# A change to a kernel

A Trainium2 kernel in Tile. Each change is traced through the code before it is run; then its result is given, and at the end why.

## The inputs

From the reference program:

~~~python
D_MODEL = 1024
BATCH = 1
SEQ = 1024
DEPTH = 1
MEM_LEN = 256
N_HEADS_MLA = 8
QK_NOPE_DIM = 64
QK_ROPE_DIM = 32
QK_HEAD_DIM = QK_NOPE_DIM + QK_ROPE_DIM
V_HEAD_DIM = 64
Q_LORA_RANK = 3 * D_MODEL // 8
KV_LORA_RANK = D_MODEL // 4
MLA_WIDTH = N_HEADS_MLA * V_HEAD_DIM
CONV_WIDTH = D_MODEL // 2
CONV_K = 3
N_HEADS_MEM = 4
MEM_HEAD_DIM = 128
MEM_WIDTH = N_HEADS_MEM * MEM_HEAD_DIM
N_BRANCH = 3
ROPE_BASE = 10000.0
Q_BLOCK = 128
EPS = 1e-6
IN_SIZES = (Q_LORA_RANK, KV_LORA_RANK, QK_ROPE_DIM,
            CONV_WIDTH, CONV_WIDTH, CONV_WIDTH,
            MEM_WIDTH,
            MLA_WIDTH, CONV_WIDTH, MEM_WIDTH,
            N_BRANCH * D_MODEL)
IN_WIDTH = sum(IN_SIZES)
kernel_name = 'hybrid_mla_shortconv_memxattn_encoder'
_drawn_inputs = setup_inputs
def setup_inputs(seed: int = 0) -> dict:
    key = jax.random.key(seed)
    ks = jax.random.split(key, 24)
    def nrm(k, shape, scale):
        return jax.random.normal(k, shape, jnp.float32) * scale
    def gain(k, shape):
        return 1.0 + 0.1 * jax.random.normal(k, shape, jnp.float32)
    x = nrm(ks[0], (BATCH, SEQ, D_MODEL), 1.0)
    mem = nrm(ks[1], (BATCH, MEM_LEN, D_MODEL), 1.0)
    offset = jax.random.randint(ks[2], (BATCH, 1), 0, 1024, dtype=jnp.int32)
    positions = jnp.arange(SEQ, dtype=jnp.int32)[None, :] + offset
    return {
        'x': x,
        'mem': mem,
        'positions': positions,
        'norm_g': gain(ks[3], (DEPTH, D_MODEL)),
        'w_in': nrm(ks[4], (DEPTH, D_MODEL, IN_WIDTH), D_MODEL ** -0.5),
        'b_gate': nrm(ks[5], (DEPTH, N_BRANCH * D_MODEL), 0.1),
        'q_norm_g': gain(ks[6], (DEPTH, Q_LORA_RANK)),
        'w_uq': nrm(ks[7], (DEPTH, Q_LORA_RANK, N_HEADS_MLA * QK_HEAD_DIM), Q_LORA_RANK ** -0.5),
        'kv_norm_g': gain(ks[8], (DEPTH, KV_LORA_RANK)),
        'w_ukv': nrm(ks[9], (DEPTH, KV_LORA_RANK, N_HEADS_MLA * (QK_NOPE_DIM + V_HEAD_DIM)), KV_LORA_RANK ** -0.5),
        'q_head_g': gain(ks[10], (DEPTH, QK_HEAD_DIM)),
        'k_head_g': gain(ks[11], (DEPTH, QK_HEAD_DIM)),
        'conv_w': nrm(ks[12], (DEPTH, CONV_K, CONV_WIDTH), CONV_K ** -0.5),
        'conv_b': nrm(ks[13], (DEPTH, CONV_WIDTH), 0.1),
        'mem_norm_g': gain(ks[14], (DEPTH, D_MODEL)),
        'w_mkv': nrm(ks[15], (DEPTH, D_MODEL, 2 * MEM_WIDTH), D_MODEL ** -0.5),
        'mem_q_g': gain(ks[16], (DEPTH, MEM_HEAD_DIM)),
        'mem_k_g': gain(ks[17], (DEPTH, MEM_HEAD_DIM)),
        'w_br_attn': nrm(ks[18], (DEPTH, MLA_WIDTH, D_MODEL), MLA_WIDTH ** -0.5),
        'w_br_conv': nrm(ks[19], (DEPTH, CONV_WIDTH, D_MODEL), CONV_WIDTH ** -0.5),
        'w_br_mem': nrm(ks[20], (DEPTH, MEM_WIDTH, D_MODEL), MEM_WIDTH ** -0.5),
        'w_out': nrm(ks[21], (DEPTH, D_MODEL, D_MODEL), D_MODEL ** -0.5),
    }
def setup_inputs(seed=0):
    import zlib
    import numpy as np
    out = dict(_drawn_inputs(seed))
    spreads = {}
    factors = {'b_gate': 4.716,
     'q_norm_g': 8.0,
     'kv_norm_g': 8.0,
     'q_head_g': 8.0,
     'k_head_g': 8.0,
     'mem_norm_g': 8.0,
     'mem_q_g': 8.0,
     'mem_k_g': 8.0,
     'conv_b': 6.672}
    for name, (base, spread) in spreads.items():
        noise = np.random.default_rng([zlib.crc32(name.encode()), seed]).standard_normal(out[name].shape)
        drawn = base * np.exp(spread * noise) if base else spread * noise
        out[name] = __import__('jax').numpy.asarray(drawn.astype(out[name].dtype))
    for name, factor in factors.items():
        out[name] = (out[name] * factor).astype(out[name].dtype)
    return out
~~~

## The kernel

This version passes the check below. Parts that the changes do not touch are left out, as marked.

~~~python
from contextlib import ExitStack
import numpy as np
import concourse.bass as bass
import concourse.tile as tile
from concourse import mybir
from concourse.masks import make_identity
F32 = mybir.dt.float32
F32R = mybir.dt.float32r
I32 = mybir.dt.int32
U16 = mybir.dt.uint16
AF = mybir.ActivationFunctionType
ALU = mybir.AluOpType
AX = mybir.AxisListType
PSUM = bass.MemoryType.PSUM
P = 128
SEQ = [(0,0),(1,0),(2,0),(0,1),(1,1),(3,0),(2,1)]
RB = (2,8,14)
XB = 4
WE = "VPVPVPVP"
PULLS = [0,12,24,24,24,24,24,48,96]
S = 1024
D = 1024
TB = S // P
KT = D // P
M = 256
H = 8
DN, DR, DH, DV = 64, 32, 96, 64
QL, KL = 384, 256
HM, DM = 4, 128
EPS = 1e-6
MAGIC = 12582912.0
NB = 256
def _turn_parts():
    from fractions import Fraction
    two_pi = Fraction("6.28318530717958647692528676655900576839433879875021164194988918461563281257241799725606965068")
    rest = 1 / two_pi
    parts = []
    for i in range(5):
        unit = Fraction(1, 2 ** (14 + 12 * i))
        q = rest / unit
        n = q.numerator // q.denominator
        parts.append(float(n * unit))
        rest -= n * unit
    return parts
def _halves(t, x):
    t = t.bitcast(U16)
    if len(t.shape) == 2:
        return t.rearrange("p (c h) -> p h c", h=2)[:, x]
    return t.rearrange("p a (c h) -> p h a c", h=2)[:, x]
def step(gen, n=10 ** 9):
    for _, _ in zip(range(n), gen):
        pass
class K:
    def __init__(self, tc, a):
        self.tc = tc
        self.nc = tc.nc
        self.a = a
    def split(self, raw, hi, lo, eng="P", eng_lo=None):
        nc = self.nc
        eng_lo = eng_lo or eng
        if eng == "P":
            nc.gpsimd.tensor_scalar(out=hi, in0=raw, scalar1=1.0, scalar2=1.0, op0=ALU.mult, op1=ALU.mult)
        elif eng == "A":
            nc.scalar.copy(hi, raw)
        else:
            nc.vector.tensor_copy(hi, raw)
        e = nc.gpsimd if eng_lo == "P" else nc.vector
        e.tensor_tensor(out=lo, in0=raw, in1=hi.bitcast(F32), op=ALU.subtract)
    def planes(self, src, pl, plt):
        n = pl.shape[-1]
        for x in range(2):
            self.nc.vector.tensor_copy(pl[:, x], _halves(src, x))
            self.nc.sync.dma_start_transpose(plt[:, x], pl[:, x])
    def words(self, out, plt):
        for x in range(2):
            self.nc.scalar.copy(_halves(out, x), plt[:, x])
    def evac(self, ps, hi, lo, scale=None):
        nc = self.nc
        if scale is None:
            nc.scalar.copy(hi, ps)
            nc.vector.tensor_tensor(out=lo, in0=ps, in1=hi.bitcast(F32), op=ALU.subtract)
        else:
            nc.scalar.activation(out=hi, in_=ps, func=AF.Copy, scale=scale)
            nc.vector.scalar_tensor_tensor(out=lo, in0=ps, scalar=scale, in1=hi.bitcast(F32), op0=ALU.mult, op1=ALU.subtract)
    def rstd(self, out, ssq, n):
        nc = self.nc
        k = ssq.shape[-1]
        nc.vector.tensor_scalar(out=out, in0=ssq, scalar1=1.0 / n, scalar2=EPS, op0=ALU.mult, op1=ALU.add)
        nc.gpsimd.tensor_tensor(out=out, in0=out, in1=self.nhalf[:, :k], op=ALU.pow)
    def mm3(self, out, lh, ll, rh, rl, f, e):
        mm = self.nc.tensor.matmul
        mm(out, lh, rh, start=f, stop=False)
        mm(out, lh, rl, start=False, stop=False)
        mm(out, ll, rh, start=False, stop=e)
    def pool(self, st, name, bufs=1, side="left", **k):
        return st.enter_context(self.tc.tile_pool(name=name, bufs=bufs, side=side, reuse_waits="tile", **k))
    def psum(self, st, name):
        return st.enter_context(self.tc.tile_pool(name=name, bufs=1, space=PSUM, reuse_waits="tile"))
    def run(self):
        tc, nc, a = self.tc, self.nc, self.a
        with ExitStack() as st:
            const = self.pool(st, "const")
            dram = st.enter_context(tc.tile_pool(name="dram", bufs=1, space=bass.MemoryType.DRAM))
            self.const = const
            self.ident = const.tile([P, P], F32, name="ident")
            make_identity(nc, self.ident)
            self.nhalf = const.tile([P, 8], F32, name="nhalf")
            nc.gpsimd.memset(self.nhalf, -0.5)
            nc.scalar.activation(out=const.tile([P, 8], F32, name="warm"), in_=self.nhalf, func=AF.Sin)
            sm = self.small = const.tile([P, 132], F32, name="small")
# ... lines 111 to 114 left out
            d["r"] = dram.tile([8, P, 3, S], F32, name="d_r")
            for n in ("ga", "gm"):
                d[n] = dram.tile([P, 4, S], F32, name="d_" + n)
            for n in ("oc", "om", "oa"):
                for x in "hl":
                    d[n + x] = dram.tile([P, 4, S], F32, name="d_%s%s" % (n, x))
            for n in "qk":
                d[n] = dram.tile([H, DH, 2, S], F32, name="d_" + n)
            d["v"] = dram.tile([P, TB, H, 2 * DV], F32, name="d_v")
            self.st = st
            self.s_o = st.enter_context(ExitStack())
            with ExitStack() as s2:
                sh = st.enter_context(ExitStack())
                hp = self.pool(sh, "hT")
                self.hh = hp.tile([P, KT, S], F32R, name="hh")
                self.hl = hp.tile([P, KT, S], F32R, name="hl")
# ... lines 131 to 133 left out
    def rope_tables(self, pool, pos, big, big2):
        nc, a, v = self.nc, self.a, self.nc.vector
        sh = [P, TB, 16]
        self.tabs = pool.tile([P, 2, 2, TB, 2, 16], F32, name="tabs")
        inv = self.small[:, 52:68]
        gr = self.small[:, 68:132].rearrange("p (i d) -> p i d", d=DR)
        gs = pool.tile([P, 2, DR], F32, name="gs")
        v.tensor_scalar_mul(gs[:, :, :16], gr[:, :, 16:], -1.0)
        v.tensor_copy(gs[:, :, 16:], gr[:, :, :16])
        posf = pool.tile([P, TB], F32, name="posf")
        v.tensor_copy(posf, pos)
        ang, t = (big2[:, i * 128:(i + 1) * 128].rearrange("p (t c) -> p t c", c=16) for i in range(2))
        hl, n2, f2 = (big[:, i * 256:(i + 1) * 256].rearrange("p (a t c) -> p a t c", a=2, c=16) for i in range(3))
        hi, lo = hl[:, 0], hl[:, 1]
# ... lines 148 to 159 left out
        h_, n_, f_ = flat(hl), flat(n2), flat(f2)
# ... lines 161 to 192 left out
        for i in range(2):
            for j, (tr, g) in enumerate(((cs, gr), (sn, gs))):
                v.tensor_tensor(out=self.tabs[:, i, j], in0=tr.unsqueeze(2).broadcast_to([P, TB, 2, 16]),
                                in1=g[:, i].rearrange("p (a b) -> p a b", a=2).unsqueeze(1).broadcast_to([P, TB, 2, 16]), op=ALU.mult)
                yield
    def phase1(self, sr):
        tc, nc, a, d = self.tc, self.nc, self.a, self.d
        v, gp = nc.vector, nc.gpsimd
        with ExitStack() as st:
            wk = self.pool(st, "wk0")
            sl = st.enter_context(ExitStack())
            wlp = self.pool(sl, "wlat", side="right")
            xp = self.pool(sl, "xp", side="right")
            s_ps = sl.enter_context(ExitStack())
            ps = self.psum(s_ps, "ps0")
            man = sl.enter_context(ExitStack())
            man.enter_context(tc.manual_schedule(engines={mybir.EngineType.PE}))
            gl = wk.tile([P, QL + KL], F32, name="gl")
            wh = wlp.tile([P, KT, 672], F32R, name="wh")
            wl = wlp.tile([P, KT, 672], F32R, name="wl")
            X, HN, LT, KN, QN = {}, {}, {}, {}, {}
            def load_x(tb):
                x = xp.tile([P, D], F32, name="raw", bufs=XB)
                nc.sync.dma_start(x, a["x"][tb * P:(tb + 1) * P, :])
                xt = xp.tile([P, KT, P], F32, name="raw", bufs=XB)
                nc.sync.dma_start(xt, a["xt"][tb])
                X[tb] = x, xt
            def stA1(tb):
                x = X[tb][0]
                st1 = wk.tile([P, 2], F32, name="st1", bufs=3)
                nc.scalar.activation(out=x, in_=x, func=AF.Square, accum_out=st1[:, 0:1])
                self.rstd(st1[:, 1:2], st1[:, 0:1], D)
                rb = ps.tile([P, 4, P], F32, name="tr", bufs=2)[:, 0, :]
                nc.tensor.transpose(rb, st1[:, 1:2].broadcast_to([P, P]), self.ident)
                X[tb] += rb,
            def stA(tb, n=2):
                ts = slice(tb * P, (tb + 1) * P)
                if len(X[tb]) == 2:
                    stA1(tb)
                _, xt, rb = X.pop(tb)
                for g in range(n):
                    ks = range(g * KT // n, (g + 1) * KT // n)
                    c = slice(ks[0], ks[-1] + 1)
                    for kt in ks:
                        v.scalar_tensor_tensor(out=xt[:, kt, :], in0=xt[:, kt, :], scalar=self.gc[:, kt:kt + 1], in1=rb, op0=ALU.mult, op1=ALU.mult)
                    self.split(xt[:, c], self.hh[:, c, ts], self.hl[:, c, ts], "A", "V")
            def stB(*tbs, rb={}):
                acc = {}
                for tb in tbs:
                    t = [ps.tile([P, 512], F32, name=n, bufs=3) for n in ("pq", "pk")]
                    acc[tb] = t[0][:, :QL], t[1][:, :KL + DR]
                seq = [(kt, tb) for kt in range(KT) for tb in tbs]
                if len(tbs) == 2:
                    seq = [(k, t) for k, t in SEQ] + [(k, t) for k, t in seq if (k, t) not in SEQ]
                for i, (kt, tb) in enumerate(seq):
                        if i in rb:
                            rb[i]()
                        pq, pk = acc[tb]
                        ts = slice(tb * P, (tb + 1) * P)
                        h_, l_ = self.hh[:, kt, ts], self.hl[:, kt, ts]
                        f, e = kt == 0, kt == KT - 1
                        for lhs, w, s_, e_ in ((h_, wh, f, False), (h_, wl, False, False), (l_, wh, False, e)):
                            nc.tensor.matmul(pq, lhs, w[:, kt, :QL], start=s_, stop=e_)
                            nc.tensor.matmul(pk, lhs, w[:, kt, QL:], start=s_, stop=e_)
                for tb in tbs:
                    finB(tb, *acc[tb])
            def finB(tb, pq, pk):
                kro = wk.tile([P, 4, DR], F32, name="kro", bufs=TB)
                kp = kro[:, 0, :]
                nc.scalar.copy(kp, pk[:, KL:])
                s = wk.tile([P, 5], F32, name="st2", bufs=TB)
                ls = wk.tile([P, QL + KL], F32, name="ls", bufs=TB - 1)
                nc.scalar.activation(out=ls[:, :QL], in_=pq, func=AF.Square, scale=QL ** -0.5, accum_out=s[:, 0:1])
                nc.scalar.activation(out=ls[:, QL:], in_=pk[:, :KL], func=AF.Square, scale=KL ** -0.5, accum_out=s[:, 1:2])
                nc.scalar.activation(out=kro[:, 1, :], in_=kp, func=AF.Square, accum_out=s[:, 4:5])
                self.rstd(s[:, 2:4], s[:, 0:2], 1.0)
                v.scalar_tensor_tensor(out=ls[:, :QL], in0=pq, scalar=s[:, 2:3], in1=gl[:, :QL], op0=ALU.mult, op1=ALU.mult)
                v.scalar_tensor_tensor(out=ls[:, QL:], in0=pk[:, :KL], scalar=s[:, 3:4], in1=gl[:, QL:], op0=ALU.mult, op1=ALU.mult)
                HN[tb] = (ls, kro, s[:, 4:5])
            def stC(tb):
                ls = HN[tb][0]
                hi = wk.tile([P, 5, P], F32R, name="lath")
                lo = wk.tile([P, 5, P], F32R, name="latl")
                for c0, n in ((0, 3), (3, 2)):
                    tr = ps.tile([P, 4, P], F32, name="tr", bufs=2)
                    for j in range(n):
                        nc.tensor.transpose(tr[:, j, :], ls[:, (c0 + j) * P:(c0 + j + 1) * P], self.ident)
                    self.evac(tr[:, :n, :], hi[:, c0:c0 + n, :], lo[:, c0:c0 + n, :])
                LT[tb] = (hi, lo)
            def stD(tb):
                hi, lo = LT.pop(tb)
                _, kro, spe = HN.pop(tb)
                kp = kro[:, 0, :]
                tabs = self.tabs
                v.tensor_tensor(out=kro[:, 1, :], in0=kp, in1=tabs[:, 1, 0, tb].rearrange("p a b -> p (a b)"), op=ALU.mult)
                v.tensor_tensor(out=kro[:, 2, :16], in0=kp[:, 16:], in1=tabs[:, 1, 1, tb, 0, :], op=ALU.mult)
                v.tensor_tensor(out=kro[:, 2, 16:], in0=kp[:, :16], in1=tabs[:, 1, 1, tb, 1, :], op=ALU.mult)
                v.tensor_tensor(out=kro[:, 3, :], in0=kro[:, 1, :], in1=kro[:, 2, :], op=ALU.add)
                pv = ps.tile([P, 4, 2, DV], F32, name="mm", bufs=4)
                for k in range(2):
                    self.mm3(pv, hi[:, 3 + k, :], lo[:, 3 + k, :], wkh[:, k, 512:], wkl[:, k, 512:], k == 0, k == 1)
                vst = wd.tile([P, 4, 4, DV], F32R, name="vst")
                self.evac(pv, vst[:, :, 0:4:3, :], vst[:, :, 1:3, :])
                nc.sync.dma_start(d["v"][:, tb].rearrange("p h c -> p (h c)"), vst.rearrange("p a b c -> p (a b c)").bitcast(F32))
                pk = ps.tile([P, H, DN], F32, name="mm", bufs=4)
                for k in range(2):
                    self.mm3(pk, hi[:, 3 + k, :], lo[:, 3 + k, :], wkh[:, k, :512], wkl[:, k, :512], k == 0, k == 1)
                kn = KN[tb] = wd.tile([P, H, DH], F32, name="kn")
                sq = wd.tile([P, H, DN], F32, name="sq")
                nc.scalar.activation(out=sq, in_=pk, func=AF.Square)
                s = wd.tile([P, 2 * H], F32, name="kst", bufs=2)
                v.tensor_reduce(out=s[:, :H], in_=sq, axis=AX.X, op=ALU.add)
                v.tensor_scalar_add(s[:, :H], s[:, :H], spe)
                self.rstd(s[:, H:], s[:, :H], DH)
                v.tensor_tensor(out=kn[:, :, :DN], in0=pk, in1=s[:, H:].unsqueeze(2).broadcast_to([P, H, DN]), op=ALU.mult)
                v.tensor_tensor(out=kn[:, :, DN:], in0=kro[:, 3, :].unsqueeze(1).broadcast_to([P, H, DR]),
                                 in1=s[:, H:].unsqueeze(2).broadcast_to([P, H, DR]), op=ALU.mult)
                qn = QN[tb] = wd.tile([P, H, DH], F32, name="qn")
                s = wd.tile([P, 2 * H], F32, name="qst", bufs=2)
                pqs = []
                for g in range(2):
                    pq = ps.tile([P, 4, DH], F32, name="mm", bufs=4)
                    pqs.append(pq)
                    for k in range(3):
                        self.mm3(pq, hi[:, k, :], lo[:, k, :], wqh[:, k, g * 384:(g + 1) * 384], wql[:, k, g * 384:(g + 1) * 384], k == 0, k == 2)
                    hs = slice(4 * g, 4 * g + 4)
                    sq = wd.tile([P, H, DN], F32, name="sq").rearrange("p a b -> p (a b)")[:, :4 * DH].rearrange("p (a b) -> p a b", b=DH)
                    nc.scalar.activation(out=sq, in_=pq, func=AF.Square)
                    rs = slice(H + 4 * g, H + 4 * g + 4)
                    v.tensor_reduce(out=s[:, hs], in_=sq, axis=AX.X, op=ALU.add)
                    self.rstd(s[:, rs], s[:, hs], DH)
                    v.tensor_tensor(out=qn[:, hs, :], in0=pq, in1=s[:, rs].unsqueeze(2).broadcast_to([P, 4, DH]), op=ALU.mult)
                rb = wd.tile([P, H, DR], F32, name="rb")
                tab = lambda i, j: self.tabs[:, 0, i, tb, j, :].unsqueeze(1).broadcast_to([P, H, 16])
                gp.tensor_tensor(out=rb[:, :, :16], in0=qn[:, :, DN + 16:], in1=tab(1, 0), op=ALU.mult)
                gp.tensor_tensor(out=rb[:, :, 16:], in0=qn[:, :, DN:DN + 16], in1=tab(1, 1), op=ALU.mult)
                gp.tensor_tensor(out=qn[:, :, DN:], in0=qn[:, :, DN:],
                                 in1=self.tabs[:, 0, 0, tb].rearrange("p a b -> p (a b)").unsqueeze(1).broadcast_to([P, H, DR]), op=ALU.mult)
                gp.tensor_tensor(out=qn[:, :, DN:], in0=qn[:, :, DN:], in1=rb, op=ALU.add)
            def stE(tb):
                for N, n in ((KN, "k"), (QN, "q")):
                    src, pl = N[tb], self.pl[n]
                    t = N[tb] = wd.tile([P, 2, H, P], U16, name="plt", bufs=1)
                    for x in range(2):
                        v.tensor_copy(pl[:, x, :, :DH], _halves(src, x))
                        nc.sync.dma_start_transpose(t[:, x], pl[:, x].rearrange("p a b -> p (a b)"))
            def stF(tb):
                ts = slice(tb * P, (tb + 1) * P)
                for src, dst, i in ((KN.pop(tb), d["k"], 1), (QN.pop(tb), d["q"], 0)):
                    for g in range(2):
                        hs = slice(4 * g, 4 * g + 4)
                        w = wd.tile([DH, 4, P], F32, name="pw", bufs=2)
                        for x in range(2):
                            nc.scalar.copy(_halves(w, x), src[:DH, x, hs])
                        t = wd.tile([DH, 4, 2, P], F32R, name="qkt", bufs=2)
                        self.evac(w, t[:, :, 0, :], t[:, :, 1, :], self.hg[:, i:i + 1])
                        for x in range(2):
                            nc.sync.dma_start(dst[4 * g:4 * g + 4, :, x, ts].rearrange("h d s -> d h s"), t[:, :, x, :].bitcast(F32))
            s_stg = st.enter_context(ExitStack())
            stg = self.pool(s_stg, "stg")
            def load_w(kt):
                raw = stg.tile([P, 672], F32, name="sw", bufs=KT)
                nc.sync.dma_start(raw, a["w_lat"][:, kt, :])
                return raw
            warm = ps.tile([P, 4, P], F32, name="tr", bufs=2)
            for i in range(24):
                nc.tensor.transpose(warm[:, i % 4, :], self.ident, self.ident)
            load_x(0)
            pos = wk.tile([P, TB], I32, name="pos")
            nc.sync.dma_start(pos, a["positions"])
            nc.sync.dma_start(self.small, a["small"])
            raws = [load_w(kt) for kt in range(2)]
            load_x(1)
            raws += [load_w(kt) for kt in range(2, KT)]
            nc.sync.dma_start(gl, a["lat_g"].partition_broadcast(P))
            load_x(2)
            rope = self.rope_tables(wk, pos, stg.tile([P, 768], F32, name="rope1"), stg.tile([P, 256], F32, name="rope2"))
            stA(0)
            for kt in range(KT):
                self.split(raws[kt], wh[:, kt, :], wl[:, kt, :], "A", WE[kt])
            load_x(3)
            stB(0, 1, rb={RB[0]: lambda: stA(1), RB[1]: lambda: stA(2), RB[2]: lambda: stA(3)})
            for t in range(2, TB):
                if t + 2 < TB:
                    load_x(t + 2)
                    stB(t, rb={4: lambda: stA(t + 2)})
                else:
                    stB(t)
                if t == 2:
                    step(rope)
                    s_stg.close()
                    wp = self.pool(st, "wu")
                    wkh = wp.tile([P, 2, 1024], F32R, name="wkh")
                    wkl = wp.tile([P, 2, 1024], F32R, name="wkl")
                    wqh = wp.tile([P, 3, 768], F32R, name="wuqh")
                    wql = wp.tile([P, 3, 768], F32R, name="wuql")
                    up = [(a["w_ukv"], wkh, wkl, k) for k in range(2)] + [(a["w_uq"], wqh, wql, k) for k in range(3)]
                if t >= TB - 5 + 0 and up:
                    src, h_, l_, k = up.pop(0)
                    n = src.shape[-1]
                    raw = xp.tile([P, D], F32, name="raw", bufs=XB)
                    nc.sync.dma_start(raw[:, :n], src[:, k])
                    self.split(raw[:, :n], h_[:, k], l_[:, k], "A", "P")
                if t == TB - 2:
                    stC(0)
# ... lines 398 to 405 left out
            self.mm = lambda hf: ps.tile([P, 512], F32, name="fm", bufs=2)
            wd = self.pool(st, "wk1")
            self.pl = {n: wd.tile([P, 2, H, P], U16, name="pl" + n) for n in "kq"}
            for pl in self.pl.values():
                gp.memset(pl[:, :, :, DH:], 0)
            for t in range(TB):
# ... lines 412 to 414 left out
                stE(t)
                if t:
                    stF(t - 1)
                self.pull(PULLS[t])
            stF(TB - 1)
            self.pull(PULLS[TB])
    def dense(self, items):
        nc = self.nc
        raws, ws = {}, {}
        def load(i):
            if i < len(items) and i not in raws:
                raws[i] = items[i].get("raw") or self.wp.tile([P, 1024], F32, name="wraw", bufs=2)
                nc.sync.dma_start(raws[i], items[i]["src"])
        def split(i):
            if i < len(items):
                dst = items[i].get("dst")
                if dst is None:
                    dst = [self.wp.tile([P, 1024], F32R, name=n, bufs=2) for n in ("whi", "wlo")]
                load(i)
                self.split(raws[i], dst[0], dst[1], *items[i].get("eng", "P"))
                ws[i] = dst
        load(0)
# ... lines 437 to 447 left out
    def feat(self, fin):
        def body(wh, wl):
            mm = self.nc.tensor.matmul
            for hf in range(2):
# ... lines 452 to 463 left out
        return body
    def pull(self, n=10 ** 9):
        for _ in range(n):
            try:
                next(self.gen)
            except StopIteration:
                return
            self.pulled += 1
    def pull_to(self, n):
        self.pull(n - self.pulled)
    def conv_items(self, wk):
        nc, a, d, v = self.nc, self.a, self.d, self.nc.vector
        items = []
        for c in range(4):
            T = {}
            def f_c(hf, cs, o, T=T):
                if hf == 0:
                    T["cc"] = wk.tile([P, S], F32, name="cc", bufs=1)
                    T["z"] = wk.tile([P, S + 2], F32, name="z", bufs=1)
                nc.scalar.copy(T["cc"][:, cs], o)
            def f_u(hf, cs, o, T=T, c=c):
                z, cw = T["z"], self.cw
                v.tensor_tensor(out=z[:, 1 + hf * 512:513 + hf * 512], in0=o, in1=T["cc"][:, cs], op=ALU.mult)
                if hf == 1:
                    nc.gpsimd.memset(z[:, 0:1], 0.0)
                    nc.gpsimd.memset(z[:, S + 1:S + 2], 0.0)
                    t = T["t"] = wk.tile([P, S], F32, name="t", bufs=1)
                    v.tensor_scalar(out=t, in0=z[:, 0:S], scalar1=cw[:, c, 0:1], scalar2=cw[:, c, 3:4], op0=ALU.mult, op1=ALU.add)
                    v.scalar_tensor_tensor(out=t, in0=z[:, 1:S + 1], scalar=cw[:, c, 1:2], in1=t, op0=ALU.mult, op1=ALU.add)
                    v.scalar_tensor_tensor(out=t, in0=z[:, 2:S + 2], scalar=cw[:, c, 2:3], in1=t, op0=ALU.mult, op1=ALU.add)
            def f_b(hf, cs, o, T=T):
                v.tensor_tensor(out=T["t"][:, cs], in0=o, in1=T["t"][:, cs], op=ALU.mult)
            def f_g(hf, cs, o, T=T, c=c):
                t = T["t"]
                if hf == 0:
                    T["sg"] = wk.tile([P, S], F32, name="csg", bufs=1)
# ... lines 500 to 503 left out
                if hf == 1:
                    oh = wk.tile([P, S], F32R, name="coh", bufs=1)
                    ol = wk.tile([P, S], F32R, name="col", bufs=1)
# ... lines 507 to 512 left out
    def gate_items(self, name, base):
        nc, a, d, v = self.nc, self.a, self.d, self.nc.vector
        items = []
        for c in range(4):
            T = {}
            def fin(hf, cs, o, T=T, c=c):
                if hf == 0:
                    T["sg"] = self.wp.tile([P, S], F32, name="sg", bufs=3)
                sg = T["sg"]
                nc.scalar.activation(out=sg[:, cs], in_=o, func=AF.Sigmoid)
                v.tensor_tensor(out=sg[:, cs], in0=o, in1=sg[:, cs], op=ALU.mult)
                if hf == 1:
                    nc.sync.dma_start(d[name][:, c, :], sg)
            items.append(dict(src=a["w_feat"][base + c], body=self.feat(fin)))
        return items
    def r_items(self):
        nc, a, d = self.nc, self.a, self.d
        items = []
        for f in range(8):
            for b in range(3):
                T = {}
                def fin(hf, cs, o, T=T, f=f, b=b):
                    if hf == 0:
                        T["sg"] = self.wp.tile([P, S], F32, name="sg", bufs=3)
                    nc.scalar.activation(out=T["sg"][:, cs], in_=o, func=AF.Identity, bias=self.bg[:, b * 8 + f:b * 8 + f + 1])
                    if hf == 1:
                        nc.sync.dma_start(d["r"][f, :, b, :], T["sg"])
                items.append(dict(src=a["w_feat"][24 + b * 8 + f], body=self.feat(fin)))
        return items
    def phase2(self, st, sh):
        tc, nc, a, d = self.tc, self.nc, self.a, self.d
        v = nc.vector
        with ExitStack() as sm:
            mp = self.pool(sm, "mp", side="right")
            mt = M // P
            self.mk = [mp.tile([P, HM, M], F32R, name="mk" + x) for x in "hl"]
            self.mv = [mp.tile([P, mt, HM * DM], F32R, name="mv" + x) for x in "hl"]
            with ExitStack() as s2:
                self.ps = self.psum(s2, "ps1")
                self.nmm = 3
                self.mm = lambda hf: self.ps.tile([P, 512], F32, name="mm", bufs=self.nmm)
                with ExitStack() as s3:
# ... lines 555 to 560 left out
                    wq_t = [wq.tile([P, KT, 512], F32R, name="wq" + x) for x in "hl"]
# ... lines 562 to 589 left out
    def br_items(self):
# ... lines 591 to 594 left out
        sigs, acc = {}, {}
        def ahead(n):
            while n > len(sigs) and todo:
                f, b = todo.pop(0)
                t = self.wp.tile([P, S], F32, name="sg", bufs=3)
                nc.sync.dma_start(t, d["r"][f, :, b, :])
                nc.scalar.activation(out=t, in_=t, func=AF.Sigmoid)
                sigs[f, b] = t
        self.ahead = ahead
        items = []
        for g, b, n in order:
            def body(wh, wl, g=g, b=b, n=n):
                mm = nc.tensor.matmul
                rh, rl = self.o[n]
                for x in range(2):
# ... lines 610 to 613 left out
                    if first:
                        acc[f] = (self.acc2 if f in (2, 3) else self.accp).tile([P, S], F32, name="acc", bufs=2)
# ... lines 616 to 636 left out
    def mem_norm(self, wk):
        nc, a, v = self.nc, self.a, self.nc.vector
        gb = wk.tile([P, D], F32, name="mgb")
        nc.sync.dma_start(gb, a["mem_norm_g"].partition_broadcast(P))
        for t_ in range(M // P):
            ts = slice(t_ * P, (t_ + 1) * P)
            x = wk.tile([P, D], F32, name="mx")
            nc.sync.dma_start(x, a["mem"][ts, :])
            xs = wk.tile([P, D], F32, name="mxs")
            s1 = wk.tile([P, 2], F32, name="ms1", bufs=2)
# ... lines 647 to 650 left out
            for g in range(2):
                tr = self.ps.tile([P, 4, P], F32, name="tr1", bufs=1)
# ... lines 653 to 657 left out
    def mkv_items(self, wk):
        nc, a = self.nc, self.a
        self.mh = wk.tile([P, KT, M], F32R, name="mh")
        self.ml = wk.tile([P, KT, M], F32R, name="ml")
        self.pm = [self.ps.tile([P, 2, 512], F32, name="pm", bufs=2) for _ in range(M // P)]
        items = []
        for kt in range(KT):
            def body(wh, wl, kt=kt):
                f, e = kt == 0, kt == KT - 1
                for t_ in range(M // P):
                    ts = slice(t_ * P, (t_ + 1) * P)
                    for lhs, w, s_, e_ in ((self.mh, wh, f, False), (self.mh, wl, False, False), (self.ml, wh, False, e)):
                        for hf in range(2):
                            nc.tensor.matmul(self.pm[t_][:, hf, :], lhs[:, kt, ts], w[:, hf * 512:hf * 512 + 512], start=s_, stop=e_)
                            yield
            items.append(dict(src=a["w_mkv"][:, kt, :], body=body))
        return items
    def mem_kv_a(self, wk):
        self.mkn = []
        for t_ in range(M // P):
            self.evac(self.pm[t_][:, 1, :], self.mv[0][:, t_, :], self.mv[1][:, t_, :])
            kn = wk.tile([P, HM, DM], F32, name="mkn", bufs=2)
            self.head_norm(wk, kn, self.pm[t_][:, 0, :].rearrange("p (h d) -> p h d", d=DM), HM, DM)
            self.mkn.append(kn)
    def mem_kv_b(self, wk):
        nc = self.nc
        for t_ in range(M // P):
            ts = slice(t_ * P, (t_ + 1) * P)
            tr = self.ps.tile([P, 4, P], F32, name="tr1", bufs=1)
            for h in range(HM):
                nc.tensor.transpose(tr[:, h, :], self.mkn[t_][:, h, :], self.ident)
            self.evac(tr, self.mk[0][:, :, ts], self.mk[1][:, :, ts], self.mg[:, 1:2])
            self.pull(12)
    def head_norm(self, wk, out, ps, nh, dh):
        nc = self.nc
        sq = wk.tile([P, nh, dh], F32, name="hsq")
        nc.scalar.activation(out=sq, in_=ps, func=AF.Square)
        s = wk.tile([P, 2 * nh], F32, name="hst", bufs=3)
        nc.vector.tensor_reduce(out=s[:, :nh], in_=sq, axis=AX.X, op=ALU.add)
        self.rstd(s[:, nh:], s[:, :nh], dh)
        nc.vector.tensor_tensor(out=out, in0=ps, in1=s[:, nh:].unsqueeze(2).broadcast_to([P, nh, dh]), op=ALU.mult)
    def mem_attn(self, st, wq, swq):
# ... lines 700 to 703 left out
        wk = self.pool(st, "wk3", bufs=2, side="right")
        QN, QT, PR, PT = {}, {}, {}, {}
        def q(tb):
            ts = slice(tb * P, (tb + 1) * P)
            pq = ps.tile([P, 512], F32, name="mm", bufs=3)
            for kt in range(KT):
                self.mm3(pq, self.hh[:, kt, ts], self.hl[:, kt, ts], wq[0][:, kt, :], wq[1][:, kt, :], kt == 0, kt == KT - 1)
            QN[tb] = wk.tile([P, HM, DM], F32, name="qn")
            self.head_norm(wk, QN[tb], pq.rearrange("p (h d) -> p h d", d=DM), HM, DM)
        def qt(tb):
            tr = ps.tile([P, 4, P], F32, name="tr", bufs=2)
            for h in range(HM):
                nc.tensor.transpose(tr[:, h, :], QN[tb][:, h, :], self.ident)
            del QN[tb]
            QT[tb] = (wk.tile([P, HM, P], F32R, name="qh"), wk.tile([P, HM, P], F32R, name="ql"))
            self.evac(tr, *QT[tb], self.mg[:, 0:1])
        def sm(tb):
            qh, ql = QT.pop(tb)
            s = ps.tile([P, HM, M], F32, name="s")
            for h in range(HM):
                self.mm3(s[:, h, :], qh[:, h, :], ql[:, h, :], self.mk[0][:, h, :], self.mk[1][:, h, :], True, True)
            mx = wk.tile([P, 4 * HM], F32, name="mx4", bufs=3)
            v.tensor_reduce(out=mx[:, 0:HM], in_=s, axis=AX.X, op=ALU.max)
            v.tensor_scalar_mul(mx[:, HM:2 * HM], mx[:, 0:HM], -sc)
            p = PR[tb] = wk.tile([P, HM, M], F32, name="p")
# ... lines 729 to 732 left out
        def t(tb):
            blk, j = divmod(tb, NB // P)
            js = slice(j * P, (j + 1) * P)
            p = PR.pop(tb)
            if j == 0:
                PT[blk] = [[wk.tile([P, 2, mt, NB], F32R, name="pt" + x) for x in "hl"] for _ in range(2)]
            for g in range(2):
                tr = ps.tile([P, 2, mt, P], F32, name="tr", bufs=2)
                for h in range(2):
                    for k in range(mt):
                        nc.tensor.transpose(tr[:, h, k, :], p[:, 2 * g + h, k * P:(k + 1) * P], self.ident)
                self.evac(tr, PT[blk][g][0][:, :, :, js], PT[blk][g][1][:, :, :, js])
        def o(blk):
            bs = slice(blk * NB, (blk + 1) * NB)
            pts = PT.pop(blk)
            for g in range(2):
                gs = slice(2 * g, 2 * g + 2)
                gm = wk.tile([P, 2, NB], F32, name="gm", bufs=1)
                nc.sync.dma_start(gm, d["gm"][:, gs, bs])
                ob = wk.tile([P, 2, NB], F32, name="om", bufs=1)
                po = ps.tile([P, 2, NB], F32, name="po")
# ... lines 754 to 759 left out
                oh = wk.tile([P, 2, NB], F32R, name="omh", bufs=1)
                ol = wk.tile([P, 2, NB], F32R, name="oml", bufs=1)
# ... lines 762 to 784 left out
    def open_heads(self):
        self.HD = {}
        self.s_kvq = self.st.enter_context(ExitStack())
        self.kvq = self.pool(self.s_kvq, "kvq", bufs=2)
        self.QB = {}
        self.load_q(0)
        self.load_head(0)
        self.load_q(1)
    def load_head(self, h):
        if h >= H:
            return
        nc, d, kp = self.nc, self.d, self.kvq
        k = kp.tile([DH, 2, S], F32R, name="k")
        vv = kp.tile([P, TB, 2 * DV], F32R, name="v")
        nc.sync.dma_start(k.bitcast(F32), d["k"][h])
        nc.sync.dma_start(vv.bitcast(F32), d["v"][:, :, h, :])
        self.HD[h] = (k, vv)
    def load_q(self, u):
        h, c = divmod(u, S // NB)
        if h < H:
            q = self.QB[u] = self.kvq.tile([DH, 2, NB], F32R, name="q", bufs=3)
            self.nc.sync.dma_start(q.bitcast(F32), self.d["q"][h][:, :, c * NB:(c + 1) * NB])
    def mla(self, st, sh):
# ... lines 808 to 811 left out
        NBLK = S // NB
        self.o = {}
        wk_s = st.enter_context(ExitStack())
        wk = self.pool(wk_s, "wk5", side="right")
# ... lines 816 to 818 left out
        def sm(i):
# ... lines 820 to 825 left out
            s = ps.tile([P, S], F32, name="s", bufs=2)
# ... lines 827 to 830 left out
            mx = wk.tile([P, 4], F32, name="mx", bufs=4)
            v.reduce_max(out=mx[:, 0:1], in_=s, axis=AX.X)
            v.tensor_scalar_mul(mx[:, 1:2], mx[:, 0:1], -sc)
            p = wk.tile([P, S], F32, name="p", bufs=2)
# ... lines 835 to 837 left out
            pl = wk.tile([P, 2, S], U16, name="pl", bufs=2)
            PL[i] = wk.tile([P, 2, TB, P], U16, name="plt", bufs=3)
# ... lines 840 to 842 left out
        def t(i):
            u, j = divmod(i, nj)
            js = slice(j * P, (j + 1) * P)
            if j == 0:
                PT[u] = [wk.tile([P, TB, NB], F32R, name="pt" + x) for x in "hl"]
            pl = PL.pop(i).rearrange("p h a b -> p h (a b)")
            p = wk.tile([P, TB, P], F32, name="pw", bufs=2)
            pw = halves(p.rearrange("p a b -> p (a b)"))
            nc.scalar.copy(pw[:, 0], pl[:, 0])
            nc.scalar.copy(pw[:, 1], pl[:, 1])
            self.split(p, PT[u][0][:, :, js], PT[u][1][:, :, js], "P", "V")
        def pv(u):
# ... lines 855 to 858 left out
            po = ps.tile([P, NB], F32, name="po")
# ... lines 860 to 864 left out
            if od == 0 and blk == 0:
                cur["o"] = wk.tile([P, S], F32, name="o", bufs=1)
            o = cur["o"]
            a0, b0 = (0, 64) if od == 0 else (64, 0)
            tmp = wk.tile([P, NB], F32, name="otmp")
            nc.scalar.copy(tmp[a0:a0 + 64, :], po[b0:b0 + 64, :])
            v.tensor_tensor(out=o[a0:a0 + 64, bs], in0=po[a0:a0 + 64, :], in1=tmp[a0:a0 + 64, :], op=ALU.add)
            if od == 1:
                gp = nc.gpsimd
                oh = wk.tile([P, NB], F32R, name="oah")
                ol = wk.tile([P, NB], F32R, name="oal")
                ga = wk.tile([P, NB], F32, name="ga")
# ... lines 877 to 881 left out
        N = H * TB
# ... lines 883 to 906 left out
    def alloc_o(self, pool, n):
        self.o[n] = [pool.tile([P, 4, S], F32R, name=n + x) for x in "hl"]
    def load_o(self, n):
        for k in range(4):
            for t, x in zip(self.o[n], "hl"):
                self.nc.sync.dma_start(t[:, k, :].bitcast(F32), self.d[n + x][:, k, :])
    def open_out(self):
        self.accp = self.pool(self.st, "acc")
        self.alloc_o(self.pool(self.s_o, "om"), "om")
        self.load_o("om")
    def phase3(self, st):
# ... lines 918 to 920 left out
        with ExitStack() as s2:
            yp = self.pool(st, "y", side="right")
            self.y = [[yp.tile([P, S], F32R, name="y%d%s" % (f, x)) for x in "hl"] for f in range(6)]
# ... lines 924 to 932 left out
            self.y += [[yp.tile([P, S], F32R, name="y%d%s" % (f, x)) for x in "hl"] for f in (6, 7)]
# ... lines 934 to 937 left out
        for f in range(8):
            raw = wp.tile([P, S], F32, name="wraw", bufs=2)
            nc.sync.dma_start(raw, a["w_out"][:, f, :])
            hi, lo = (wo_p.tile([P, D], F32R, name="wo%d%s" % (f, x)) for x in "hl")
            self.split(raw, hi, lo, *("AV" if f % 2 else "PP"))
            wo.append((hi, lo))
        def load_xr(tb):
            x = self.accp.tile([P, D], F32, name="acc", bufs=2) if tb % 4 < 2 else wp.tile([P, D], F32, name="sg", bufs=3)
            nc.sync.dma_start(x, a["x"][tb * P:(tb + 1) * P, :])
            return x
        def fin(tb, c, po, x):
            v.tensor_tensor(out=x[:, c], in0=po, in1=x[:, c], op=ALU.add)
            nc.sync.dma_start(a["out"][tb * P:(tb + 1) * P, c], x[:, c])
        def mm(po, f, tb, c):
            ts = slice(tb * P, (tb + 1) * P)
            self.mm3(po, self.y[f][0][:, ts], self.y[f][1][:, ts], wo[f][0][:, c], wo[f][1][:, c], f == 0, f == 7)
        half = [slice(0, 512), slice(512, 1024)]
        xs = [load_xr(tb) for tb in range(4)]
        po = [[ps.tile([P, 512], F32, name="mm", bufs=8) for _ in half] for _ in range(4)]
# ... lines 957 to 962 left out
        for tb in range(4, TB):
            x = load_xr(tb)
            n = 512 if tb < TB - 1 else 256
            for c0 in range(0, D, n):
                c = slice(c0, c0 + n)
                o = ps.tile([P, 512], F32, name="mm", bufs=8)[:, :n]
# ... lines 969 to 971 left out
_SHAPES = {
# ... lines 973 to 1006 left out
def kernel(**inputs):
# ... lines 1008 to 1011 left out
    for name, arr in layout(inputs).items():
        assert arr.shape == _SHAPES[name]
        arrays["in_" + name] = arr
        aps[name] = nc.dram_tensor("in_" + name, arr.shape, mybir.dt.from_np(arr.dtype), kind="ExternalInput").ap()
    out = nc.dram_tensor("out_0_dram", (1, S, D), F32, kind="ExternalOutput").ap()
# ... lines 1017 to 1022 left out
~~~

## The check

Each version is built for the chip and then run in the instruction-level simulator with its race detector on. The run must end, and the outputs must be finite and agree with the reference within bounds. A version can fail by a data race, a semaphore race, a deadlock, NaN or inf, wrong values, a read of memory that it has not written, or a refusal by the build. The simulator fills memory that was never written with NaN and refuses most reads of bytes that still belong to an earlier tile. Tile gives a tile its slot at its first write; tiles of one tag take their slots in the order in which the code first writes them, while other ready work may be reordered; a deadlock over slots is found when the kernel is built.

## Change 1, to the kernel above

~~~diff
--- before.py
+++ after.py
@@ -13,11 +13,12 @@
 AX = mybir.AxisListType
 PSUM = bass.MemoryType.PSUM
 P = 128
-SEQ = [(0,0),(1,0),(2,0),(0,1),(1,1),(3,0),(2,1)]
-RB = (2,8,14)
+LATE = (0, 1.5, 1.2)
+RB = (1,30,46)
 XB = 4
-WE = "VPVPVPVP"
-PULLS = [0,12,24,24,24,24,24,48,96]
+WE = "PPVPVPVP"
+PD = [(0,0,0,0,0)]+[(6,6,6,6,6)]*7
+PULLS = [0] * 8 + [60]
 S = 1024
 D = 1024
 TB = S // P
@@ -207,16 +208,19 @@
             ps = self.psum(s_ps, "ps0")
             man = sl.enter_context(ExitStack())
             man.enter_context(tc.manual_schedule(engines={mybir.EngineType.PE}))
-            gl = wk.tile([P, QL + KL], F32, name="gl")
+            gl = wlp.tile([P, QL + KL], F32, name="gl")
             wh = wlp.tile([P, KT, 672], F32R, name="wh")
             wl = wlp.tile([P, KT, 672], F32R, name="wl")
             X, HN, LT, KN, QN = {}, {}, {}, {}, {}
+            def load_x1(tb):
+                X[tb] = xp.tile([P, D], F32, name="raw", bufs=XB),
+                nc.sync.dma_start(X[tb][0], a["x"][tb * P:(tb + 1) * P, :])
+            def load_x2(tb):
+                X[tb] += xp.tile([P, KT, P], F32, name="raw", bufs=XB),
+                nc.sync.dma_start(X[tb][1], a["xt"][tb])
             def load_x(tb):
-                x = xp.tile([P, D], F32, name="raw", bufs=XB)
-                nc.sync.dma_start(x, a["x"][tb * P:(tb + 1) * P, :])
-                xt = xp.tile([P, KT, P], F32, name="raw", bufs=XB)
-                nc.sync.dma_start(xt, a["xt"][tb])
-                X[tb] = x, xt
+                load_x1(tb)
+                load_x2(tb)
             def stA1(tb):
                 x = X[tb][0]
                 st1 = wk.tile([P, 2], F32, name="st1", bufs=3)
@@ -241,19 +245,18 @@
                 for tb in tbs:
                     t = [ps.tile([P, 512], F32, name=n, bufs=3) for n in ("pq", "pk")]
                     acc[tb] = t[0][:, :QL], t[1][:, :KL + DR]
-                seq = [(kt, tb) for kt in range(KT) for tb in tbs]
-                if len(tbs) == 2:
-                    seq = [(k, t) for k, t in SEQ] + [(k, t) for k, t in seq if (k, t) not in SEQ]
-                for i, (kt, tb) in enumerate(seq):
-                        if i in rb:
-                            rb[i]()
-                        pq, pk = acc[tb]
-                        ts = slice(tb * P, (tb + 1) * P)
-                        h_, l_ = self.hh[:, kt, ts], self.hl[:, kt, ts]
-                        f, e = kt == 0, kt == KT - 1
-                        for lhs, w, s_, e_ in ((h_, wh, f, False), (h_, wl, False, False), (l_, wh, False, e)):
-                            nc.tensor.matmul(pq, lhs, w[:, kt, :QL], start=s_, stop=e_)
-                            nc.tensor.matmul(pk, lhs, w[:, kt, QL:], start=s_, stop=e_)
+                seq = [(kt + LATE[i] + 1.6 * (tb != tbs[0]), kt, i, tb) for kt in range(KT) for i in range(3) for tb in tbs]
+                seq = [x[1:] for x in (sorted(seq) if len(tbs) > 1 else seq)]
+                n = {tb: 0 for tb in tbs}
+                for i, (kt, t, tb) in enumerate(seq):
+                    if i in rb:
+                        rb[i]()
+                    ts = slice(tb * P, (tb + 1) * P)
+                    lhs = (self.hl if t == 2 else self.hh)[:, kt, ts]
+                    w = (wl if t == 1 else wh)[:, kt]
+                    n[tb] += 1
+                    for o, c in zip(acc[tb], (slice(0, QL), slice(QL, 672))):
+                        nc.tensor.matmul(o, lhs, w[:, c], start=n[tb] == 1, stop=n[tb] == 3 * KT)
                 for tb in tbs:
                     finB(tb, *acc[tb])
             def finB(tb, pq, pk):
@@ -271,8 +274,8 @@
                 HN[tb] = (ls, kro, s[:, 4:5])
             def stC(tb):
                 ls = HN[tb][0]
-                hi = wk.tile([P, 5, P], F32R, name="lath")
-                lo = wk.tile([P, 5, P], F32R, name="latl")
+                hi = wk.tile([P, 5, P], F32R, name="lath", bufs=2)
+                lo = wk.tile([P, 5, P], F32R, name="latl", bufs=2)
                 for c0, n in ((0, 3), (3, 2)):
                     tr = ps.tile([P, 4, P], F32, name="tr", bufs=2)
                     for j in range(n):
@@ -294,6 +297,7 @@
                 vst = wd.tile([P, 4, 4, DV], F32R, name="vst")
                 self.evac(pv, vst[:, :, 0:4:3, :], vst[:, :, 1:3, :])
                 nc.sync.dma_start(d["v"][:, tb].rearrange("p h c -> p (h c)"), vst.rearrange("p a b c -> p (a b c)").bitcast(F32))
+                self.pull(PD[tb][0])
                 pk = ps.tile([P, H, DN], F32, name="mm", bufs=4)
                 for k in range(2):
                     self.mm3(pk, hi[:, 3 + k, :], lo[:, 3 + k, :], wkh[:, k, :512], wkl[:, k, :512], k == 0, k == 1)
@@ -307,6 +311,7 @@
                 v.tensor_tensor(out=kn[:, :, :DN], in0=pk, in1=s[:, H:].unsqueeze(2).broadcast_to([P, H, DN]), op=ALU.mult)
                 v.tensor_tensor(out=kn[:, :, DN:], in0=kro[:, 3, :].unsqueeze(1).broadcast_to([P, H, DR]),
                                  in1=s[:, H:].unsqueeze(2).broadcast_to([P, H, DR]), op=ALU.mult)
+                self.pull(PD[tb][1])
                 qn = QN[tb] = wd.tile([P, H, DH], F32, name="qn")
                 s = wd.tile([P, 2 * H], F32, name="qst", bufs=2)
                 pqs = []
@@ -321,8 +326,9 @@
                     rs = slice(H + 4 * g, H + 4 * g + 4)
                     v.tensor_reduce(out=s[:, hs], in_=sq, axis=AX.X, op=ALU.add)
                     self.rstd(s[:, rs], s[:, hs], DH)
+                    self.pull(PD[tb][2 + g])
                     v.tensor_tensor(out=qn[:, hs, :], in0=pq, in1=s[:, rs].unsqueeze(2).broadcast_to([P, 4, DH]), op=ALU.mult)
-                rb = wd.tile([P, H, DR], F32, name="rb")
+                rb = wd.tile([P, H, DN], F32, name="sq")[:, :, :DR]
                 tab = lambda i, j: self.tabs[:, 0, i, tb, j, :].unsqueeze(1).broadcast_to([P, H, 16])
                 gp.tensor_tensor(out=rb[:, :, :16], in0=qn[:, :, DN + 16:], in1=tab(1, 0), op=ALU.mult)
                 gp.tensor_tensor(out=rb[:, :, 16:], in0=qn[:, :, DN:DN + 16], in1=tab(1, 1), op=ALU.mult)
@@ -357,29 +363,39 @@
             warm = ps.tile([P, 4, P], F32, name="tr", bufs=2)
             for i in range(24):
                 nc.tensor.transpose(warm[:, i % 4, :], self.ident, self.ident)
-            load_x(0)
+            raws = []
+            load_x1(0)
+            load_x2(0)
+            nc.sync.dma_start(self.small, a["small"])
+            raws.append(load_w(0))
+            load_x1(1)
+            raws.append(load_w(1))
+            load_x2(1)
+            raws.append(load_w(2))
+            raws.append(load_w(3))
+            raws.append(load_w(4))
+            raws.append(load_w(5))
+            raws.append(load_w(6))
+            raws.append(load_w(7))
             pos = wk.tile([P, TB], I32, name="pos")
             nc.sync.dma_start(pos, a["positions"])
-            nc.sync.dma_start(self.small, a["small"])
-            raws = [load_w(kt) for kt in range(2)]
-            load_x(1)
-            raws += [load_w(kt) for kt in range(2, KT)]
             nc.sync.dma_start(gl, a["lat_g"].partition_broadcast(P))
             load_x(2)
-            rope = self.rope_tables(wk, pos, stg.tile([P, 768], F32, name="rope1"), stg.tile([P, 256], F32, name="rope2"))
-            stA(0)
+            stA(0, 4)
             for kt in range(KT):
                 self.split(raws[kt], wh[:, kt, :], wl[:, kt, :], "A", WE[kt])
             load_x(3)
-            stB(0, 1, rb={RB[0]: lambda: stA(1), RB[1]: lambda: stA(2), RB[2]: lambda: stA(3)})
+            stB(0, 1, rb={RB[0]: lambda: stA(1, 4), RB[1]: lambda: stA(2), RB[2]: lambda: stA(3)})
             for t in range(2, TB):
                 if t + 2 < TB:
                     load_x(t + 2)
-                    stB(t, rb={4: lambda: stA(t + 2)})
+                    stB(t, rb={12: lambda: stA(t + 2)})
                 else:
                     stB(t)
+                if t == 4:
+                    big = xp.tile([P, D], F32, name="raw", bufs=XB)
+                    step(self.rope_tables(wk, pos, big[:, :768], big[:, 768:]))
                 if t == 2:
-                    step(rope)
                     s_stg.close()
                     wp = self.pool(st, "wu")
                     wkh = wp.tile([P, 2, 1024], F32R, name="wkh")
@@ -412,6 +428,7 @@
                 stD(t)
                 if t + 1 < TB:
                     stC(t + 1)
+                self.pull(PD[t][4])
                 stE(t)
                 if t:
                     stF(t - 1)
~~~

### Trace

1. The diff, hunk by hunk.
   - Constants: `SEQ` goes; `LATE`, `PD`, and new `RB`, `WE`, `PULLS` appear.
   - `gl` moves from `wk` to `wlp`. `load_x` splits into `load_x1` and `load_x2`, same tag `raw`, `XB=4`.
   - `stB`: matmul order into `pq`/`pk`, with `start`/`stop` from a counter `n[tb]`.
   - `stC`: `lath` and `latl` get two slots.
   - `stD`: four pulls, and `rb` becomes a view of a `sq` tile.
   - Startup: DMA order, `stA(0, 4)`, no rope scratch in `stg`.
   - Loop: callback index 12. The rope tables are built at `t == 4` in a `raw` tile.
   - Second loop: a pull before `stE`.

2. `gl`. Its writer is still `nc.sync.dma_start(gl, a["lat_g"].partition_broadcast(P))`, ahead of the first `finB`. So `wlp` outlives them. The name and shape [128, 640] are unchanged.

3. `load_x` and the `raw` tag. First writes run x0, xt0, x1, xt1, x2, xt2, x3, xt3. Four slots hold the first four, and each later tile waits until one of them is released: x0 by the Square in `stA1(0)`, xt0 by the splits of `stA(0)`, and x1 and xt1 by `stA(1)`, which comes later in the code, inside `stB(0, 1)`. Does anything in `stA(1)` need x3? Of the loaded data it reads only x1, xt1 and `self.gc`. `X[tb] += tile,` keeps the tuple at length 2 until `stA1` makes it 3, so `len(X[tb]) == 2` holds in `stA`. There is no cycle.

4. `stB` for the pair. `seq` has 8*3*2 = 48 entries of (key, kt, i, tb). For tb 0 the keys are kt, kt+1.5, kt+1.2; for tb 1 they are 1.6 more. Sorted, the first are (0; kt0, i0, tb0), (1; kt1, i0, tb0), (1.2; kt0, i2, tb0), (1.5; kt0, i1, tb0), then (1.6; kt0, i0, tb1). Is `hh` of block 1 read before `stA(1)` writes it? `rb[1]` runs at index 1 and the first tb 1 entry is at index 4, so it is written first in the code. Indices 30 and 46 are both below 48, so `stA(2)` and `stA(3)` are traced.

5. Operand pairing. i = 0 gives hh with wh, i = 1 hh with wl, i = 2 hl with wh, the same three products as before. The slices 0:384 and 384:672 match `pq` and `pk` (288 = 256+32). `start` is true at `n[tb] == 1`, `stop` at 24 = 3*8. The Trainium skill's PSUM page says a first matmul clears bits over its whole 2 KiB bank. `pq` and `pk` of each block are separate [128, 512] fp32 tiles, one bank each, so four groups open at once clear only their own. The sum is complete, in another order.

6. Single blocks. `seq` is not sorted and has 24 entries, so index 12 exists and `stA(t + 2)` is traced. The lambda reads `t` of `phase1`, while the `t` inside `stB` is local. `acc` keeps its views when that local is rebound.

7. PE is in manual order. `tr` has two slots: warm, rb0, rb1, rb2, rb3. rb1 at index 1 needs warm done; rb2 needs the VectorE reads of rb0, which depend on x0, xt0, `self.gc` and constants; rb3 needs those of rb1. None depends on a later matmul. Banks: 3 + 3 + 2 = 8.

8. Weights. Eight `sw` slots, eight loads in kt order, so `raws[kt]` matches. `self.small` is loaded before `stA(0)` reads `self.gc`. `WE[1]` is now "P": a GpSimd subtract of SBUF operands, legal.

9. Rope at `t == 4`. `big` is a `raw` tile of 1024 columns; 768 and 256 fit the three 256-wide and two 128-wide views. `raw` order there is x6, xt6 (read by `stA(6)` inside `stB(4)`), big, the `up` tile, then x7. The big tile is released once the tables are made, all traced at once by `step`. `pos` is in `wk` and its DMA comes earlier. Is `self.tabs` read before `t == 4`? Its printed readers are in `stD`, in the second loop. Part of `rope_tables` is left out; the same views reach it with the same shapes.

10. `lath`/`latl`. `stC(0)` runs at t = 6, `stC(t+1)` after `stD(t)`; a second slot only loosens a wait. `ls` with 7 slots: block 7 needs ls0, released by `stC(0)`, before `stB(7)`.

11. `rb` as `sq`. The tag has one slot of 2048 bytes. Order in one `stD`: sq of k, two sq of q, then rb. Each earlier one is read by its `tensor_reduce` before the next write. Both halves 0:16 and 16:32 are written before `in1=rb` reads [128, 8, 32]. The next block's `sq` waits for that add, which waits on nothing later.

12. Space in the second loop, bytes per partition.
   - const: 512+32+32+544 = 1120; hT: 65536.
   - wk0: kro 4096, ls 17920, lath/latl 10240, tabs 4096, gs 256, pos and posf 64, st1 96, st2 256: 37024.
   - wu: 16384+18432 = 34816.
   - wk1: pl 8192, vst 4096, kn 3072, sq 2048, kst/qst 256, qn 3072, plt 4096, pw 4096, qkt 8192: 37120.
   - `self.wp` with wraw, whi, wlo, sg: 36864, if open then.

   The total is 212480 against about 212,800. It fits by about 350 bytes; the opening of `self.wp` is in left-out lines. The net growth is 5120-2560-1024 = 1536. In the first loop: 1120+65536+37024+34816+45568+16384 = 200448, fits.

13. Pulls. Old total 276; new 7*30+60 = 270. The pulled matmuls write `fm` banks (2), while `stD` uses `mm` (4) and `stC` uses `tr` (2): 8 in all. Could a pull inside `stD` wait on `stD`? The item bodies read `hh`/`hl` and their own weights, and `fin` writes `sg`. Could the generator be suspended across a pool closing? `feat`, `dense` and lines 398 to 405 are partly left out. With 24 matmuls per half, 276 also stops mid-half (11.5), so 270 (11.25) is no new kind of state if a pull is one matmul; with another unit this cannot be settled.

14. Weighing. No printed line gives a fault. The riskiest new access is the read of block 1 in the reordered `stB`, closed by `rb[1]` running before index 4. What remains is the narrow space sum and the changed pull total at the end of `phase1`, both leaning on unseen lines. The forecast is a pass.

Verdict before the run: it passes the check (chance of passing: 77 in 100).

### Result

The version passed the check.

## Why change 1 passed

A near version read memory that it had not written, or went out of bounds:

~~~text
RuntimeError: Attempt to read data for sbuf tensor hh_85 (id: 10) accessed memory that's uninitialized
~~~

From that version to this one (the hunks that bear on the fault; 6 others are left out):

~~~diff
--- before.py
+++ after.py
@@ -14,9 +14,10 @@
 PSUM = bass.MemoryType.PSUM
 P = 128
-LATE = (0, 2.5, 1.2)
-RB = (6,24,42)
+LATE = (0, 1.5, 1.2)
+RB = (1,30,46)
 XB = 4
 WE = "PPVPVPVP"
-PULLS = [0,12,24,24,24,24,24,48,96]
+PD = [(0,0,0,0,0)]+[(6,6,6,6,6)]*7
+PULLS = [0] * 8 + [60]
 S = 1024
 D = 1024
@@ -245,5 +246,5 @@
                     t = [ps.tile([P, 512], F32, name=n, bufs=3) for n in ("pq", "pk")]
                     acc[tb] = t[0][:, :QL], t[1][:, :KL + DR]
-                seq = [(kt + LATE[i] + 2 * (tb != tbs[0]), kt, i, tb) for kt in range(KT) for i in range(3) for tb in tbs]
+                seq = [(kt + LATE[i] + 1.6 * (tb != tbs[0]), kt, i, tb) for kt in range(KT) for i in range(3) for tb in tbs]
                 seq = [x[1:] for x in (sorted(seq) if len(tbs) > 1 else seq)]
                 n = {tb: 0 for tb in tbs}
@@ -382,5 +386,5 @@
                 self.split(raws[kt], wh[:, kt, :], wl[:, kt, :], "A", WE[kt])
             load_x(3)
-            stB(0, 1, rb={RB[0]: lambda: stA(1), RB[1]: lambda: stA(2), RB[2]: lambda: stA(3)})
+            stB(0, 1, rb={RB[0]: lambda: stA(1, 4), RB[1]: lambda: stA(2), RB[2]: lambda: stA(3)})
             for t in range(2, TB):
                 if t + 2 < TB:
~~~

The easiest place to break was the first read of block 1 in the reordered `stB(0, 1)`. The order is `sorted(seq)` on `kt + LATE[i] + 1.6 * (tb != tbs[0])`. The first keys are 0, 1, 1.2 and 1.5, all for block 0, and then 1.6 for block 1, so block 1's `self.hh` is first read at index 4. `RB = (1,30,46)` calls `stA(1, 4)` at index 1, before that matmul in the code, so the write exists before the read and the read waits for it.

The near version had `LATE = (0, 2.5, 1.2)`, an offset of 2 and `RB = (6,24,42)`. Its keys run 0, 1, 1.2, then 2. The tie at 2 is broken by kt, which puts kt 0 of block 1 ahead of kt 2 of block 0, so block 1 is read at index 3. `stA(1)` came only at index 6. The message names `hh_85` as uninitialized; the block 1 columns are the likely bytes, since it names no instruction.

The rule comes from the code and the message: a read placed before its writer has nothing to depend on.

The sums stay whole. Each block's `n[tb]` gives one `start` and a `stop` at 24, and each accumulator has its own bank, so the bank-wide clear of `has_written` described on the Trainium skill's PSUM page touches no other group.

The trace in hindsight. The forecast was right. Step 4 decided it: index 4 for the first read of block 1 against a callback at index 1, the very distance the near version got wrong. One step is false in a detail: step 8 says that `WE[1]` is now "P", but `WE[1]` was already "P"; the entry that changed is `WE[0]`, from "V" to "P". The conclusion of that step, a legal GpSimd subtract of SBUF operands, holds for `WE[0]` too. The recount agrees: 24 products per block, 8 PSUM banks, 212480 of about 212,800 bytes, and pull totals of 276 and 270. Step 12 rested partly on unseen pools, step 13 on the unseen unit of a pull, and steps 8 and 9 on the unseen definition of `self.gc` and body of `rope_tables`. The pass settles that the space fits the build and that the pulls inside `stD` neither deadlock nor spoil a value in the simulator. The chip was not run.

To carry over. When a matmul order is built by sorting keys and the producers are called at fixed positions in it, list the first sorted entries, ties included, and check that each producer's position is no later than the first entry that reads its block.
